# A change to a kernel

A Trainium2 kernel in raw Bass. Each change is traced through the code before it is run; then its result is given, and at the end why.

## The inputs

From the reference program:

~~~python
D_MODEL = 1024
BATCH = 1
SEQ = 256
DEPTH = 2
PL_DIM = 256
N_EVEN = (DEPTH + 1) // 2
N_ODD = DEPTH // 2
CONV_A_WIDTH = D_MODEL
CONV_A_KERNEL = 3
GDN_HEADS = 8
GDN_HEAD_DIM = 128
GDN_WIDTH = GDN_HEADS * GDN_HEAD_DIM
GDN_CONV_KERNEL = 4
GDN_CHUNK = 64
HGRN_HEAD_DIM = 128
HGRN_WIDTH = 2 * D_MODEL
HGRN_HEADS = HGRN_WIDTH // HGRN_HEAD_DIM
HGRN_CHUNK = 32
EVEN_IN = 4 * CONV_A_WIDTH + 4 * GDN_WIDTH + 2 * GDN_HEADS
EVEN_MIX = CONV_A_WIDTH + GDN_WIDTH
ODD_IN = 4 * HGRN_WIDTH
ODD_MIX = HGRN_WIDTH
DEEPNORM_ALPHA = (2.0 * DEPTH) ** 0.25
DEEPNORM_BETA = (8.0 * DEPTH) ** -0.25
NORM_EPS = 1e-5
DEPTH_2 = 1
N_MIXERS = 3
RMS_EPS = 1e-6
BLOCK = 128
NEG = -1e30
SWA_HEAD_DIM = 64
SWA_HEADS = D_MODEL // SWA_HEAD_DIM
SWA_KV_HEADS = SWA_HEADS // 8
SWA_GROUP = SWA_HEADS // SWA_KV_HEADS
WINDOW = 128
SB_HEAD_DIM = 64
SB_HEADS = D_MODEL // SB_HEAD_DIM
RET_QK_DIM = 256
RET_HEADS = D_MODEL // RET_QK_DIM
RET_V_DIM = 2 * RET_QK_DIM
D_FF = 4 * D_MODEL
def setup_inputs(seed=0):
    out = dict(first_inputs(seed))
    for name, value in second_inputs(seed + 1).items():
        if name != "x":
            out[name + "_2"] = value
    return out
def setup_inputs(seed=0):
    import zlib
    import numpy as np
    out = dict(_drawn_inputs(seed))
    spreads = {}
    factors = {'gdn_norm_g': 8.0,
     'lower_bounds': 8.0,
     'hgrn_norm_g': 8.0,
     'attn_norm_2': 6.432,
     'mlp_norm_2': 9.416,
     'final_norm_2': 8.113,
     'swa_sinks_2': 8.0}
    for name, (base, spread) in spreads.items():
        noise = np.random.default_rng([zlib.crc32(name.encode()), seed]).standard_normal(out[name].shape)
        drawn = base * np.exp(spread * noise) if base else spread * noise
        out[name] = __import__('jax').numpy.asarray(drawn.astype(out[name].dtype))
    for name, factor in factors.items():
        out[name] = (out[name] * factor).astype(out[name].dtype)
    return out
~~~

## The kernel

This version passes the check below. Parts that the changes do not touch are left out, as marked.

~~~python
from contextlib import ExitStack
import concourse.bass as bass
from concourse import mybir
F32 = mybir.dt.float32
F32R = mybir.dt.float32r
I32 = mybir.dt.int32
ALU = mybir.AluOpType
ACT = mybir.ActivationFunctionType
AX_X = mybir.AxisListType.X
P = 128
T = 256
NT = T // P
D = 1024
KT = D // P
# ... lines 15 to 29 left out
LEVELS = [1, 2, 4, 8, 16, 32, 64]
# ... lines 31 to 35 left out
TABLE = TAIL + KT * 16
C_ID, C_UPTO, C_AFTER, C_ONES = 0, P, 2 * P, 3 * P
C_NEG = 4 * P
C_NEG1T = C_NEG + 6 * 64
# ... lines 40 to 42 left out
C_ALL = C_DIST + 3 * P + 1
# ... lines 44 to 62 left out
        first = [(name, c, 0, half) for c in range(2) for half in range(2)]
# ... lines 64 to 77 left out
for _n, (_name, _i, _g, _half) in enumerate(LOADS):
# ... lines 79 to 102 left out
    BEFORE[_g] = _used[PAIR[_g]]
    _used[PAIR[_g]] += 1
    _last = PAIR[_g]
# ... lines 106 to 113 stand in the diff
def pe_step(half, s, g):
    return half * len(PE_STEPS) + PE_STEPS.index((s, g)) + 1
def dve_step(half, s, g):
    return half * len(DVE_STEPS) + DVE_STEPS.index((s, g)) + 1
# ... lines 118 to 121 left out
def build(nc, a, units, x_turned, p_turned, table, consts, out):
    with ExitStack() as ctx:
        def sem(name):
            return ctx.enter_context(nc.semaphore(name))
        def sb(name, shape, dt=F32, stack=ctx):
            return stack.enter_context(nc.sbuf_tensor(name, shape, dt))
# ... lines 128 to 130 left out
        con = sb("con", [P, C_ALL])
        columns = sb("columns", [P, TABLE])
        colA = columns[:, 0:STACK_A]
        colB = columns[:, STACK_A:STACK_A + STACK_B]
        gate_rows = columns[:, GATE_ROWS:GATE_ROWS + 2 * GH].rearrange("p (r h) -> p r h", r=2)
        sink_row = columns[:, SINKS:SINKS + AH]
        tail_w = columns[:, TAIL:TABLE].rearrange("p (k c) -> p k c", k=KT)
# ... lines 138 to 143 left out
        ctx.enter_context(nc.sbuf_tensor("quarter_ahead", [P, (192 - used) % 256 // 4], F32))
        x_hi = sb("x_hi", [P, KT, T], F32R)
        x_lo = sb("x_lo", [P, KT, T], F32R)
        rsum = sb("rsum", [P, 2, 4])
        ctx.enter_context(nc.sbuf_tensor("in_step", [P, 8], F32))
# ... lines 149 to 157 left out
        yb_hi = sb("yb_hi", [P, GH, T], F32R)
        yb_lo = sb("yb_lo", [P, GH, T], F32R)
        ident = con[:, C_ID:C_ID + P]
# ... lines 161 to 168 stand in the diff
        nslope = con[:, C_DIST + 3 * P:C_DIST + 3 * P + 1]
        with ExitStack() as ph:
            vT = sb("vT", [P, GH, T], stack=ph)
# ... lines 172 to 180 left out
            EL = sb("EL", [P, 2, 4 * P], stack=ph)
            AT = sb("AT", [P, 2, 4 * P], stack=ph)
            LT = sb("LT", [P, 2, 4 * P], stack=ph)
            XN = sb("XN", [P, 2, 4 * P], stack=ph)
            XT = sb("XT", [P, 2, 4 * P], stack=ph)
# ... lines 186 to 188 left out
            o_gated = (KX[:, 0, :], XT[:, 1, :])
# ... lines 190 to 225 left out
        low_banks = ctx.enter_context(nc.psum_tensor("bank01", [P, 1024], F32))
        SB = [low_banks[:, 0:512], low_banks[:, 512:1024]]
# ... lines 228 to 241 left out
        consts_loaded = sem("consts_loaded")
# ... lines 243 to 271 left out
        h_copied = sem("h_copied")
        ya_u = sem("ya_u")
        ya_tap = sem("ya_tap")
# ... lines 275 to 280 stand in the diff
        gdn_exp = sem("gdn_exp")
        gdn_squares = sem("gdn_squares")
        gdn_level = sem("gdn_level")
# ... lines 284 to 352 left out
        vec_chain, act_chain = sem("vec_chain"), sem("act_chain")
# ... lines 354 to 363 left out
        block = ctx.enter_context(nc.Block())
        @block.sync
        def _(sp):
# ... lines 367 to 371 left out
            for u in range(1, SPLITS):
# ... lines 373 to 380 left out
                if u == 2:
                    sp.dma_start(columns[:, :], table).then_inc(columns_loaded, 16)
                if u == 3:
                    sp.dma_start(con[:, 0:C_NEG], consts[:, 0:C_NEG]).then_inc(rest_loaded, 16)
# ... lines 385 to 424 left out
        def _(pe):
# ... lines 426 to 563 left out
            def gd_dense(n):
# ... lines 565 to 571 left out
                wide_unit(half, pair_of(group, p)[1 if part in ("gd_q", "gd_z") else 0], x_hi, x_lo).then_inc(split_used, 1)
# ... lines 573 to 586 left out
            def unit(g_buf, u):
                return g_buf[:, u * P:(u + 1) * P]
            def block(g_buf, u, b, first=0):
                return g_buf[64 * b:64 * b + 64, first + u * 64:first + (u + 1) * 64]
            def even_odd(ap, s, which):
                return ap.rearrange("p (m t r) -> p m t r", t=2, r=s)[:, :, which, :]
            def crossed(g, s, h, b):
                pair, side = h // 2, h % 2
# ... lines 595 to 601 stand in the diff
                    pe.wait_ge(gdn_vector, dve_step(half, s - 1, g))
# ... lines 603 to 609 stand in the diff
                        continue
                    A, B = SB[2 * g], SB[2 * g + 1]
                    tok = slice(g * P, (g + 1) * P)
# ... lines 613 to 619 left out
                    elif s == 1:
                        pe.wait_ge(conv_silu, 3 * (2 * half + 1) + 2)
                        pe.wait_ge(gdn_vector, dve_step(half, 0, g))
                    elif s == 3:
                        pe.wait_ge(conv_silu, 3 * (2 * half + 2))
                        pe.wait_ge(gdn_vector, dve_step(half, 2, g))
                    elif s < 17:
                        pe.wait_ge(gdn_vector, dve_step(half, s - 1, g))
                    elif s == 17:
                        pe.wait_ge(gdn_vector, dve_step(half, 16, 0))
                    elif s == 18:
                        pe.wait_ge(gdn_vector, dve_step(half, 17, 0))
                    elif s == 19:
# ... lines 633 to 635 left out
                    for u, h in enumerate(heads):
                        o = slice(u * P, (u + 1) * P)
                        if s == 0:
                            pe.matmul(A[:, o], upto, unit(GAF[:, g, :], u), start=True, stop=True)
                            last = pe.matmul(B[:, o], unit(GAF[:, g, :], u), upto, start=True, stop=True)
                        elif s == 1:
                            pe.matmul(A[:, o], kT[:, h, tok], kT[:, h, tok], start=True, stop=True)
                            last = pe.matmul(B[:, o], kT[:, h, tok], qT[:, h, tok], start=True, stop=True)
                        elif s == 2:
                            last = pe.transpose(A[:, o], unit(EL[:, g, :], u), ident)
                            if g == 1:
                                last = pe.matmul(B[:, o], gt[:, 5, 1, h:h + 1].broadcast_to([P, P]), upto, start=True, stop=True)
                        elif s == 3:
                            pe.transpose(A[:, o], kT[:, h, tok], ident)
                            last = pe.transpose(B[:, o], vT[:, h, tok], ident)
# ... lines 651 to 664 stand in the diff
                        elif s == 16 and g == 0:
                            last = pe.matmul(A[:, o], unit(XT[:, 0, :], u), unit(VB[:, 0, :], u), start=True, stop=True)
                        elif s == 16:
                            last = pe.matmul(A[:, o], unit(KX[:, 1, :], u), unit(XT[:, 1, :], u), start=True, stop=True)
                        elif s == 17:
                            last = pe.matmul(B[:, o], unit(KX[:, 0, :], u), unit(XN[:, 0, :], u), start=True, stop=True)
                        elif s == 18:
                            pe.matmul(A[:, o], unit(XT[:, 1, :], u), unit(VB[:, 1, :], u), start=True, stop=False)
                            last = pe.matmul(A[:, o], unit(LT[:, 1, :], u), unit(LT[:, 0, :], u), start=False, stop=True)
                    if s == 14:
                        last.then_inc(gdn_level, 1)
                        for u in range(4):
                            for b in range(2):
                                last = pe.matmul(block(B, u, b), block(XN[:, g, :], u, b), ident64[64 * b:64 * b + 64, :], start=True, stop=True)
                    if s == 19:
                        for j in range(2):
                            u = 2 * g + j
                            pe.matmul(A[:, j * T:j * T + P], unit(XN[:, 0, :], u), unit(AT[:, 0, :], u), start=True, stop=True)
                            pe.matmul(A[:, j * T + P:(j + 1) * T], unit(LT[:, 0, :], u), unit(QD, u), start=True, stop=False)
                            last = pe.matmul(A[:, j * T + P:(j + 1) * T], unit(XN[:, 1, :], u), unit(AT[:, 1, :], u), start=False, stop=True)
                    if s == 20:
                        last = pe.matmul(B[:, :], ones, EL[:, g, :], start=True, stop=True)
                    last.then_inc(gdn_products, 1)
# ... lines 688 to 830 left out
            def q_unit(quarter, half):
# ... lines 832 to 839 left out
                wide_unit(half, bank, x_hi, x_lo).then_inc(split_used, 1)
# ... lines 841 to 893 left out
            first = at["unit"]
            at["unit"] += 4
            for t, c, q in ((0, 0, 2), (1, 0, 2), (0, 0, 3), (1, 0, 3), (0, 1, 2), (0, 1, 3), (1, 1, 2), (1, 1, 3)):
# ... lines 897 to 900 left out
                elif q == 3:
# ... lines 902 to 908 left out
            for c in range(8):
                for q in range(4):
                    if c == 0:
                        pe.wait_ge(mlp_ready, 2 * (q // 2) + 2)
                    dense_feature("up", c, q, x_hi, x_lo)
                    if c == 0 and q == 0:
                        mlp_transposes(1, 1)
# ... lines 916 to 921 stand in the diff
                ah, al = act_tiles(ch)
                wh, wl = unit_ready(u)
                for kk in range(SPLK):
# ... lines 925 to 936 left out
            first = at["unit"]
# ... lines 938 to 958 left out
        def _(act):
            raised = {}
            at = {"unit": 0}
            def link(ins, sem_=act_chain):
                ins.then_inc(sem_, 1)
                settle(sem_)
            def settle(sem_):
                raised[id(sem_)] = raised.get(id(sem_), 0) + 1
                act.wait_ge(sem_, raised[id(sem_)])
# ... lines 968 to 971 left out
            def split_until(end):
                while at["unit"] < min(end, SPLITS):
# ... lines 974 to 979 left out
                    act.activation(whi[:, u % NSPL, first:], unit_slot(u)[:, first:], ACT.Copy).then_inc(hi_done, 1)
# ... lines 981 to 986 left out
            def x_high(b):
                act.activation(x_hi[:, 2 * b:2 * b + 2, :], x_first[:, 2 * b:2 * b + 2, :], ACT.Copy).then_inc(xhi_done, 1)
                settle(xhi_done)
            def take_p(layer):
                act.wait_ge(p_loaded, 16 * (layer + 1))
                act.activation(p_hi[:, :, :], ptk[:, :, :], ACT.Copy).then_inc(p_hi_done, 1)
                settle(p_hi_done)
            def load_rows(layer):
                act.dma_start(ptk[:, :, :], p_turned[layer]).then_inc(p_loaded, 16)
                act.dma_start(gb[:, 0, :], a["ln_g"][layer:layer + 1, :].broadcast_to([P, D])).then_inc(norm_rows, 16)
                act.dma_start(gb[:, 1, :], a["ln_b"][layer:layer + 1, :].broadcast_to([P, D])).then_inc(norm_rows, 16)
# ... lines 998 to 1007 left out
            act.activation(whi[:, 0, 0:SPLK * COLS // 2], unit_slot(0)[:, 0:SPLK * COLS // 2], ACT.Copy).then_inc(first_hi, 1)
# ... lines 1009 to 1015 left out
            def gates():
                act.wait_ge(tail_turned, 1)
                act.activation(gt[:, 0:2, :, :].rearrange("p s t h -> p t s h"),
                    SB[1][:, T:T + 32].rearrange("p (t s h) -> p t s h", t=2, s=2), ACT.Copy).then_inc(tail_copied, 1)
# ... lines 1020 to 1064 left out
            def gdn(half, s):
                for g in range(2):
                    A, B = SB[2 * g], SB[2 * g + 1]
                    if s == 0:
                        act.wait_ge(gdn_products, pe_step(half, 0, g))
                        link(act.activation(A[:, :], A[:, :], ACT.Exp))
                        act.activation(B[:, :], B[:, :], ACT.Exp).then_inc(gdn_exp, 1)
                        settle(gdn_exp)
                    if s == 2 and g == 1:
                        act.wait_ge(gdn_products, pe_step(half, 2, 1))
                        act.activation(B[:, :], B[:, :], ACT.Exp).then_inc(gdn_exp, 1)
                        settle(gdn_exp)
                    if s == 18:
                        act.wait_ge(gdn_vector, dve_step(half, 17, 0))
                        hh = 4 * half + 2 * g
                        link(act.activation(B[:, :].rearrange("p (h t) -> p h t", h=2), qT[:, hh:hh + 2, :], ACT.Square,
                                            scale=(EPS * P * Q_SPREAD) ** 0.5))
                    if s == 19:
                        act.wait_ge(gdn_products, pe_step(half, 19, g))
                        act.activation(EL[:, g, :], A[:, :], ACT.Square).then_inc(gdn_squares, 1)
                        settle(gdn_squares)
                    if s == 20:
                        act.wait_ge(gdn_products, pe_step(half, 20, g))
                        link(act.activation(B[:, :], B[:, :], ACT.Ln, scale=1.0 / P, bias=EPS * Q_SPREAD * 1e-6))
                        act.activation(B[:, :], B[:, :], ACT.Exp, scale=-0.5).then_inc(gdn_rstd, 1)
                        settle(gdn_rstd)
                if s == 20:
                    for g in range(2):
                        act.wait_ge(gdn_vector, dve_step(half, 20, g))
                        hh = 4 * half + 2 * g
                        act.activation(yb_hi[:, hh:hh + 2, :], VB[:, g, :].rearrange("p (h t) -> p h t", h=2), ACT.Copy).then_inc(gdn_hi, 1)
                        settle(gdn_hi)
            def ya(j):
                group_ready("hcbz", j)
                bank = pair_of("hcbz", j)
                if j > 0:
                    act.wait_ge(ya_u, j)
                act.activation(hs[:, :], bank[0][:, 0:T], ACT.Copy).then_inc(h_copied, 1)
# ... lines 1103 to 1108 stand in the diff
                    act.wait_ge(ya_done, j)
                w = CONV_A + 2 * 8 + j
                act.activation(yf[:, :], pair_of("hcbz", j)[0][:, T:2 * T], ACT.Identity, scale=colB[:, w:w + 1]).then_inc(ya_tap, 1)
                settle(ya_tap)
            def ya_high(j):
                act.wait_ge(ya_done, j + 1)
                act.activation(ya_hi[:, j, :], pair_of("hcbz", j)[1][:, 0:T], ACT.Copy).then_inc(ya_hi_done, 1)
                settle(ya_hi_done)
            for n in range(GD_STEPS):
# ... lines 1118 to 1131 left out
                if n == 8:
                    act.dma_start(con[:, C_NEG:C_PICK], consts[:, C_NEG:C_PICK]).then_inc(consts_loaded, 16)
                if n == 40:
                    act.dma_start(con[:, C_PICK:], consts[:, C_PICK:]).then_inc(consts_loaded, 16)
                if n == 7:
                    act.activation(tail_hi[:, :, :], tail_w[:, :, :], ACT.Copy).then_inc(tail_split, 1)
                    settle(tail_split)
                if n == 9:
                    act.wait_ge(tail_out, 1)
                    act.activation(hs[0:16, :], SB[1][0:16, 0:T], ACT.Copy).then_inc(tail_rows, 1)
# ... lines 1142 to 1147 stand in the diff
                        ya(j)
                    if r == 5:
                        ya_first(j)
# ... lines 1151 to 1155 left out
                if n + 1 in GDN_FIRST:
                    tables(LOG_TABLES)
                    if n + 1 == GDN_FIRST[0]:
                        act.wait_ge(gate_sums, 1)
# ... lines 1160 to 1165 stand in the diff
                        settle(lb_exp)
                if n in GDN_AT:
# ... lines 1168 to 1174 stand in the diff
                act.wait_ge(ln_mean, 2 * layer + t + 1)
                link(act.activation(mv[:, t, 2:3], mv[:, t, 1:2], ACT.Ln, bias=EPS))
                act.activation(mv[:, t, 2:3], mv[:, t, 2:3], ACT.Exp, scale=-0.5).then_inc(ln_rstd, 1)
                settle(ln_rstd)
            def ln_high(layer, t):
                for c in range(2):
                    act.wait_ge(ln_turned, part_count(layer, t, c))
                    act.activation(ya_hi[:, 4 * c:4 * c + 4, t * P:(t + 1) * P], pair_of(OUT[layer], c)[t][:, :].rearrange("p (k t) -> p k t", k=4),
                        ACT.Copy).then_inc(ln_hi, 1)
# ... lines 1184 to 1194 left out
            def x2_high(layer, c, t):
# ... lines 1196 to 1200 left out
                act.activation(x_hi[:, 4 * c:4 * c + 4, tok], bank[:, :].rearrange("p (k t) -> p k t", k=4), ACT.Copy).then_inc(x2_hi, 1)
# ... lines 1202 to 1247 left out
            def hg_move(p, n):
# ... lines 1249 to 1252 left out
                act.activation(ranked(p, n + 1)[:, :, :, 0:s], hw[:, n % 2, :].rearrange("p (m b c) -> p m b c", b=2, c=8 * s)[:, :, :, 0:s],
                               ACT.Copy).then_inc(hg_moved, 1)
                settle(hg_moved)
            def hg_value(p):
# ... lines 1257 to 1259 left out
                act.activation(vtok[:, p % 2, :], pair_of("vz", p)[0][:, :], ACT.Copy).then_inc(hg_v, 1)
# ... lines 1261 to 1268 left out
            def hg_squares(p):
# ... lines 1270 to 1276 left out
                act.activation(sq_hi[:, :], sqo[:, :], ACT.Copy).then_inc(hg_sq_high, 1)
# ... lines 1278 to 1285 left out
            def hg_high(p):
                act.wait_ge(hg_y, p + 1)
                hi = (ya_hi, yb_hi)[p // 4]
                act.activation(hi[:, 2 * (p % 4):2 * (p % 4) + 2, :], SB[3][:, :].rearrange("p (h t) -> p h t", h=2), ACT.Copy).then_inc(hg_hi, 1)
# ... lines 1290 to 1319 left out
            act.dma_start(gb[:, 0, :], a["final_norm_2"].rearrange("(o n) -> o n", o=1).broadcast_to([P, D])).then_inc(norm_rows, 16)
            split_until(ATT_FIRST + 6 + AHEAD)
            def sinks(t):
                rows = lg[:, t % 3, :].rearrange("p (h c) -> p h c", h=2)[:, :, P:2 * P + 2:P + 1]
                act.activation(rows, sink_row[:, 2 * t:2 * t + 2].unsqueeze(2).broadcast_to([P, 2, 2]), ACT.Copy, scale=-1.0).then_inc(att_sink, 1)
# ... lines 1325 to 1327 left out
            for t in range(11):
# ... lines 1329 to 1340 left out
                if t >= 3:
                    act.wait_ge(att_o, t - 2)
                    act.activation(ya_hi[:, t - 3, :], SB[(t - 3) % 2][:, 0:T], ACT.Copy).then_inc(att_hi, 1)
# ... lines 1344 to 1346 left out
            def mlp_high(c, t):
                act.wait_ge(mlp_gained, 2 * c + t + 1)
                bank, tok = pair_of("o_att", c)[t], slice(t * P, (t + 1) * P)
                act.activation(x_hi[:, 4 * c:4 * c + 4, tok], bank[:, :].rearrange("p (k t) -> p k t", k=4), ACT.Copy).then_inc(mlp_hi, 1)
# ... lines 1351 to 1360 left out
            for c in range(8):
                split_until(FIRST_SPLIT[("up", c, 0)] + 4 + AHEAD)
                bank = pair_of("up", c)
                for b in range(2):
                    act.wait_ge(relu_done, 2 * c + b + 1)
                    link(act.activation(bank[b][:, :], bank[b][:, :], ACT.Square))
                    act.activation(act_tiles(c)[0][:, 2 * b:2 * b + 2, :], bank[b][:, :].rearrange("p (k t) -> p k t", k=2), ACT.Copy).then_inc(a_hi_done, 1)
# ... lines 1368 to 1379 left out
        def _(vec):
            raised = {}
            def link(ins, sem_=vec_chain):
                ins.then_inc(sem_, 1)
                settle(sem_)
            def settle(sem_):
                raised[id(sem_)] = raised.get(id(sem_), 0) + 1
                vec.wait_ge(sem_, raised[id(sem_)])
# ... lines 1388 to 1394 left out
            def x_low(b):
                vec.wait_ge(xhi_done, b + 1)
                two = slice(2 * b, 2 * b + 2)
                vec.tensor_tensor(x_lo[:, two, :], x_first[:, two, :], x_hi[:, two, :].bitcast(F32), ALU.subtract).then_inc(x_ready, 1)
# ... lines 1399 to 1416 left out
            def gates():
# ... lines 1418 to 1426 left out
                vec.scalar_tensor_tensor(gt[:, 5, :, :], gt[:, 5, :, :], -1.0,
                    gate_rows[:, 0, :].unsqueeze(1).broadcast_to([P, NT, GH]), ALU.mult, ALU.mult).then_inc(gates_ready, 1)
# ... lines 1429 to 1431 left out
            def four(ap):
                return ap.rearrange("p (u c) -> p u c", u=4)
# ... lines 1434 to 1468 left out
            def gate_factors(half):
                hh = slice(4 * half, 4 * half + 4)
                vec.wait_ge(k_norms, half + 1)
                link(vec.tensor_tensor(gt[:, 3, :, hh], gt[:, 2, :, hh], kn[:, 2, :, hh], ALU.mult))
                link(vec.tensor_tensor(gt[:, 8, :, hh], gt[:, 2, :, hh], kn[:, 3, :, hh], ALU.mult))
                link(vec.tensor_tensor(gt[:, 7, 1, hh], gt[:, 6, 1, hh], gt[:, 8, 1, hh], ALU.mult))
            def all64(m, rows=slice(0, P)):
                return m[rows].unsqueeze(1).broadcast_to([rows.stop - rows.start, 4, 64])
            def blocks(ap, first=0):
                return ap[:, first:first + 256].rearrange("p (u c) -> p u c", u=4)
            def banks(g):
                return (low_banks, high_banks)[g][:, :].rearrange("p (d c) -> p d c", d=2)
            def columns(ap, s, which):
                return ap.rearrange("p (n t r) -> p n t r", t=2, r=s)[:, :, which, :]
            def gdn(half, s):
                for g in range(2):
                    if (s, g) not in DVE_STEPS:
                        continue
                    if s == 14:
                        vec.wait_ge(gdn_level, 2 * half + g + 1)
                    else:
                        vec.wait_ge(gdn_products, pe_step(half, s, g))
                    A, B = SB[2 * g], SB[2 * g + 1]
                    if s == 0:
                        vec.wait_ge(gdn_exp, 3 * half + g + 1)
                        link(vec.tensor_tensor(four(EL[:, g, :]), four(A[:, :]), heads(g, 8, half), ALU.mult))
# ... lines 1495 to 1501 stand in the diff
                        if g == 1:
                            vec.wait_ge(gdn_exp, 3 * half + 3)
                            link(vec.tensor_tensor(four(QD), qT[:, 4 * half:4 * half + 4, P:T], four(B[:, :]), ALU.mult))
                        upper, lower = slice(0, 64), slice(64, P)
                        link(vec.tensor_copy(LT[upper, g, :].rearrange("p (h u c) -> p h u c", h=2, u=4),
# ... lines 1507 to 1517 stand in the diff
                        vec.tensor_tensor(four(VB[:, g, :]), four(B[:, :]), heads(g, 3, half), ALU.mult).then_inc(gdn_vector, 1)
                        settle(gdn_vector)
                    elif s == 15:
                        vec.tensor_copy(four(XT[0:64, g, :])[:, :, 64:P], blocks(B[0:64, :])).then_inc(gdn_vector, 1)
# ... lines 1522 to 1558 stand in the diff
                    elif s == 16:
                        vec.tensor_scalar(LT[:, 1, :], A[:, :], -1.0, None, ALU.mult).then_inc(gdn_vector, 1)
                        settle(gdn_vector)
                    elif s == 17:
                        vec.tensor_copy(LT[:, 0, :], B[:, :]).then_inc(gdn_vector, 1)
                        settle(gdn_vector)
                    elif s == 18:
                        vec.tensor_copy(XN[:, 1, :], A[:, :]).then_inc(gdn_vector, 1)
                        settle(gdn_vector)
                    elif s == 19:
                        vec.wait_ge(gdn_squares, 2 * half + g + 1)
                        link(vec.tensor_tensor(EL[:, g, :], B[:, :], EL[:, g, :], ALU.add), gdn_both)
                        vec.wait_ge(z_gain, 2 * half + g + 1)
                        hh = 4 * half + 2 * g
                        vec.scalar_tensor_tensor(o_gated[g].rearrange("p (h t) -> p h t", h=2), A[:, :].rearrange("p (h t) -> p h t", h=2),
                            colB[:, GDNG:GDNG + 1], szb[:, hh:hh + 2, :], ALU.mult, ALU.mult).then_inc(gdn_vector, 1)
                        settle(gdn_vector)
                    elif s == 20:
                        vec.wait_ge(gdn_rstd, 2 * half + g + 1)
                        vec.tensor_tensor(VB[:, g, :], B[:, :], o_gated[g], ALU.mult).then_inc(gdn_vector, 1)
# ... lines 1579 to 1606 left out
            for n in range(GD_STEPS):
                if n == GDN_FIRST[0]:
                    vec.wait_ge(consts_loaded, 16)
# ... lines 1610 to 1616 left out
                if n == GDN_FIRST[0] + 8:
                    gate_products(1)
                if n == GDN_FIRST[0] + 16:
                    bound_parts()
                if n == GDN_FIRST[1] + 8:
                    bounds()
                for p in range(GH // 2):
                    r = n - 8 * p
                    if r == 6:
                        take_k_sums(p)
                    if 2 <= r < 8:
# ... lines 1628 to 1633 stand in the diff
                        ya(j)
                    if r == 5:
# ... lines 1636 to 1646 stand in the diff
                vec.tensor_tensor(p_lo[:, :, :], ptk[:, :, :], p_hi[:, :, :].bitcast(F32), ALU.subtract).then_inc(p_ready, 1)
                settle(p_ready)
            def part_stats(c, i):
                link(vec.bn_stats(stats[:, i, c, :], xtok[:, i, c * COLS:(c + 1) * COLS]))
            def row_stats(squares):
                for i in range(NT):
                    link(vec.bn_aggr(mv[:, i, 0:2], stats[:, i, :, :].rearrange("p c s -> p (c s)")), mean_done if i and not squares else vec_chain)
                if squares:
                    link(vec.tensor_tensor(mv[:, :, 3:4], mv[:, :, 0:1], mv[:, :, 0:1], ALU.mult))
                    vec.tensor_tensor(mv[:, :, 1:2], mv[:, :, 1:2], mv[:, :, 3:4], ALU.add).then_inc(mean_done, 1)
                    settle(mean_done)
            def out_residual(layer, t):
                if layer == 0 and t == 0:
                    vec.wait_ge(tokens_loaded, 16)
                for c in range(2):
# ... lines 1662 to 1666 left out
                    link(vec.scalar_tensor_tensor(bank[:, :], xtok[:, t, cols], ALPHA, bank[:, :], ALU.mult, ALU.add))
# ... lines 1668 to 1758 left out
            def hg_diagonal(p):
# ... lines 1760 to 1762 left out
                for b in range(2):
                    rows = slice(64 * b, 64 * b + 64)
                    mask = ident[rows, rows].unsqueeze(1).broadcast_to([64, 4, 64]).bitcast(I32)
                    link(vec.copy_predicated(four(AA[rows, p % 2, :])[:, :, rows], mask, SB[1][rows, 0:256].rearrange("p (u c) -> p u c", u=4)),
                         hg_picked if b else vec_chain)
            def hg_blocks(p, n):
# ... lines 1769 to 1789 left out
                for b in range(2):
# ... lines 1791 to 1793 left out
                    mask = pick[s][rows, cols].rearrange("p (m c) -> p m c", c=6 * s).unsqueeze(1).broadcast_to([64, 4, 16 // s, 6 * s])
# ... lines 1795 to 1819 left out
            vec.wait_ge(consts_loaded, 32)
# ... lines 1821 to 1869 left out
            vec.scalar_tensor_tensor(ka[:, :, :], bank[0][:, :].rearrange("p (k t) -> p k t", k=2), nslope,
                root[:, :].unsqueeze(1).broadcast_to([P, 2, T]), ALU.mult, ALU.mult).then_inc(att_in, 1)
# ... lines 1872 to 1928 left out
            def o_residual(c, t):
# ... lines 1930 to 1934 left out
                vec.tensor_tensor(o, o, pair_of("o_att", c)[t][:, :], ALU.add).then_inc(r_done, 1)
# ... lines 1936 to 1966 left out
            for c in range(8):
                group_ready("up", c)
                bank = pair_of("up", c)
                for b in range(2):
                    tiles = bank[b][:, :].rearrange("p (k t) -> p k t", k=2)
                    vec.scalar_tensor_tensor(tiles, tiles, 0.0, root[:, :].unsqueeze(1).broadcast_to([P, 2, T]), ALU.max, ALU.mult).then_inc(relu_done, 1)
# ... lines 1973 to 1981 left out
            def end_square(i, parts):
                link(vec.bn_aggr(mv[:, i, 0:2], parts.rearrange("p c s -> p (c s)")))
                vec.scalar_tensor_tensor(mv[:, i, 1:2], mv[:, i, 0:1], mv[:, i, 0:1], mv[:, i, 1:2], ALU.mult, ALU.add).then_inc(mean_done, 1)
# ... lines 1985 to 1999 left out
            link(vec.tensor_tensor(o, o, pair_of("down", 0)[1][:, :], ALU.add), end_sum)
# ... lines 2001 to 2004 left out
            link(vec.tensor_tensor(o, o, pair_of("down", 1)[1][:, :], ALU.add))
            for b in range(2):
                vec.wait_ge(down_part, 5 + b)
                cols = slice(COLS + b * T, COLS + (b + 1) * T)
                link(vec.tensor_tensor(xtok[:, 1, cols], xtok[:, 1, cols], SB[b][:, 0:T], ALU.add), end_sum)
# ... lines 2010 to 2015 left out
def shape_constants():
    import numpy as np
    i, j = np.arange(P)[:, None], np.arange(P)[None, :]
    out = np.zeros((P, C_ALL), np.float32)
    out[:, C_ID:C_ID + P] = i == j
    out[:, C_UPTO:C_UPTO + P] = i <= j
    out[:, C_AFTER:C_AFTER + P] = i > j
# ... lines 2023 to 2030 stand in the diff
        block = np.arange(P) // s % 4
        rows = np.stack([block == b for b in (0, 0, 0, 1, 2, 1)], 1)
        mask = (same[:, :, None] & rows[:, None, :])[:, :, :, None].repeat(s, 3)
        out[:, C_PICK + 192 * n:C_PICK + 192 * (n + 1)] = mask.reshape(P, 192)
    key = np.arange(2 * P)[None, :]
    dist = P + i - key
    out[:, C_DIST:C_DIST + 2 * P] = np.where((dist >= 0) & (dist < P), dist, 1e30)
    out[:, C_DIST + 2 * P:C_DIST + 3 * P] = out[:, C_DIST + P:C_DIST + 2 * P]
    out[:, C_DIST + 3 * P] = np.where(np.arange(P) < 64, -2.0 ** (8.0 / AH), -2.0 ** (16.0 / AH))
    return out
def unit_layout(a, entry, part):
    import numpy as np
    name, i, g, half = entry
# ... lines 2044 to 2054 left out
    if name == "hcbz":
        w = a["w_in_even"][0][k0:k0 + SPLK * P]
        return tiles(np.concatenate([w[:, s * D + i * P:s * D + (i + 1) * P] for s in range(4)], 1))
# ... lines 2058 to 2109 left out
~~~

## The check

Each version is built for the chip and then run in the instruction-level simulator with its race detector on. The run must end, and the outputs must be finite and agree with the reference within bounds. A version can fail by a data race, a semaphore race, a deadlock, NaN or inf, wrong values, a read of memory that it has not written, or a refusal by the build. The simulator fills memory that was never written with NaN and refuses most reads of bytes that still belong to an earlier tile.

## Change 1, to the kernel above

~~~diff
--- before.py
+++ after.py
@@ -106,8 +106,8 @@
 TURNED = {g: i + 1 for i, g in enumerate(g for g in GROUPS if g not in UNITS_DONE)}
 GSTEPS = 21
 GDN_FIRST = (17, 44)
-GDN_BEHIND = [0, 1, 2, 4, 6] + list(range(7, 19)) + [19, 20, 22, 24]
-GDN_AT = {GDN_FIRST[half] + n: (half, s) for half in range(2) for s, n in enumerate(GDN_BEHIND)}
+GDN_BEHIND = [first + list(range(7, 20)) + [20, 22, last] for first, last in (([0, 1, 2, 4, 6], 25), ([0, 1, 2, 4, 6], 24))]
+GDN_AT = {GDN_FIRST[half] + n: (half, s) for half in range(2) for s, n in enumerate(GDN_BEHIND[half])}
 Q_SPREAD = 128.0
 PE_STEPS = [(s, g) for s in range(GSTEPS) for g in range(2) if (s, g) not in ((17, 1), (18, 0))]
 DVE_STEPS = PE_STEPS
@@ -161,8 +161,8 @@
         upto = con[:, C_UPTO:C_UPTO + P]
         after = con[:, C_AFTER:C_AFTER + P]
         ones = con[:, C_ONES:C_ONES + P]
-        neg = {s: con[:, C_NEG + i * 64:C_NEG + (i + 1) * 64] for i, s in enumerate(LEVELS[:6])}
-        neg1t = con[:, C_NEG1T:C_NEG1T + 64]
+        low = {s: con[:, C_NEG + i * 64:C_NEG + (i + 1) * 64] for i, s in enumerate(LEVELS[:6])}
+        low1 = low[1].bitcast(I32)
         ident64 = con[:, C_BLOCK:C_BLOCK + 64]
         pick = {s: con[:, C_PICK + 192 * i:C_PICK + 192 * (i + 1)].bitcast(I32) for i, s in enumerate((1, 4, 16))}
         dist = con[:, C_DIST:C_DIST + 3 * P]
@@ -275,6 +275,7 @@
         ya_done = sem("ya_done")
         ya_hi_done = sem("ya_hi_done")
         ya_ready = sem("ya_ready")
+        unit_blocks = sem("unit_blocks")
         gdn_gates = sem("gdn_gates")
         gdn_products = sem("gdn_products")
         gdn_vector = sem("gdn_vector")
@@ -595,7 +596,7 @@
                 across = int(side != b)
                 if s % 2 == 0:
                     return pe.matmul(block(SB[2 * g + across], pair, side), block(LT[:, g, :], h, b), block(XN[:, g, :], h, b), start=True, stop=True)
-                return pe.matmul(SB[2 * g + side][64 * b:64 * b + 64, pair * 32:(pair + 1) * 32], block(EL[:, g, :], 2 * pair + b, side, 256),
+                return pe.matmul(SB[2 * g + side][64 * b:64 * b + 64, pair * 32:(pair + 1) * 32], block(XN[:, g, :], 2 * pair + b, side, 256),
                                  even_odd(block(EL[:, g, :], 2 * across + pair, side), LEVELS[(s - 5) // 2 + 1], 0), start=True, stop=True)
             def turned_inverse(half, s):
                 for g in range(2):
@@ -603,7 +604,7 @@
                     for pair in range(2):
                         pe.transpose(unit(SB[2 * g], 2 + pair), unit(XN[:, g, :], pair), ident)
             def gdn(half, s):
-                if s in (6, 8, 10, 12):
+                if s in (4, 6, 8, 10, 12):
                     turned_inverse(half, s)
                 for g in range(2):
                     if (s, g) not in PE_STEPS:
@@ -651,14 +652,7 @@
                         elif s == 14:
                             last = pe.matmul(block(A, u, 1), block(LT[:, g, :], u, 0, 256), block(XN[:, g, :], u, 0), start=True, stop=True)
                         elif s == 15:
-                            last = pe.matmul(block(B, u, 0), block(EL[:, g, :], u, 1), block(EL[:, g, :], u, 1, 256), start=True, stop=True)
-                        elif s == 4:
-                            for b in range(2):
-                                last = pe.matmul(block(A, u, b), block(LT[:, g, :], u, b), block(XN[:, g, :], u, b), start=True, stop=True)
-                        elif s == 5:
-                            for b in range(2):
-                                last = pe.matmul(B[64 * b:64 * b + 64, u * 32:(u + 1) * 32], block(EL[:, g, :], u, b, 256),
-                                                 even_odd(block(EL[:, g, :], u, b), LEVELS[1], 0), start=True, stop=True)
+                            last = pe.matmul(block(B, u, 0), block(EL[:, g, :], u, 1), unit(XT[:, g, :], u)[64:P, 64:P], start=True, stop=True)
                         elif s < 14:
                             for h, b in ((2 * (u % 2), u // 2), (2 * (u % 2) + 1, 1 - u // 2)):
                                 last = crossed(g, s, h, b)
@@ -916,6 +910,7 @@
                 if c == 0:
                     pe.wait_ge(rstd_done, 2)
                     root_row()
+                    pe.matmul(SB[2][:, :], x_hi[:, 0, 0:P], x_hi[:, 0:2, :], start=True, stop=True)
             def down_unit(u, c, chunk, tiles, last=False):
                 ch = chunk // 2
                 pe.wait_ge(a_ready, chunk + 1)
@@ -1103,6 +1098,13 @@
                 settle(h_copied)
                 act.activation(bank[1][:, T:2 * T], bank[1][:, T:2 * T], ACT.Silu).then_inc(h_copied, 1)
                 settle(h_copied)
+            def blank(half):
+                act.wait_ge(consts_loaded, 16)
+                if half:
+                    act.wait_ge(gdn_products, pe_step(0, 19, 1))
+                act.activation(XN[:, :, 0:256].rearrange("p g (u c) -> p g u c", c=64),
+                               ident64.unsqueeze(1).unsqueeze(1).broadcast_to([P, 2, 4, 64]), ACT.Copy).then_inc(unit_blocks, 1)
+                settle(unit_blocks)
             def ya_first(j):
                 act.wait_ge(ya_u, j + 1)
                 if j > 0:
@@ -1142,6 +1144,8 @@
                     settle(tail_rows)
                 if n == 12:
                     gates()
+                if n == GDN_FIRST[1]:
+                    gdn(1, 0)
                 for j in range(KT):
                     r = n - FIRST_YA - 4 * j
                     if r == 4:
@@ -1160,6 +1164,7 @@
                         act.activation(gt[:, 6, :, :], SB[3][:, 0:2 * GH].rearrange("p (t h) -> p t h", t=2), ACT.Exp).then_inc(gate_exp, 1)
                         settle(gate_exp)
                     key_norms(GDN_FIRST.index(n + 1))
+                    blank(GDN_FIRST.index(n + 1))
                     if n + 1 == GDN_FIRST[1]:
                         act.wait_ge(lb_diff, 1)
                         act.activation(lbc[:, 0:2, :], lbc[:, 0:2, :], ACT.Exp).then_inc(lb_exp, 1)
@@ -1168,7 +1173,8 @@
                     half, s = GDN_AT[n]
                     if s in (0, 20):
                         tables(LOG_TABLES)
-                    gdn(half, s)
+                    if n != GDN_FIRST[1]:
+                        gdn(half, s)
                     if s in (2, 20):
                         tables(SILU_TABLES)
             def tile_rstd(layer, t):
@@ -1495,7 +1501,7 @@
                         vec.tensor_tensor(four(AT[:, g, :]), four(B[:, :]), all4(upto), ALU.mult).then_inc(gdn_vector, 1)
                         settle(gdn_vector)
                     elif s == 1:
-                        link(vec.tensor_tensor(EL[:, g, :], A[:, :], EL[:, g, :], ALU.mult))
+                        link(vec.scalar_tensor_tensor(EL[:, g, :], A[:, :], -1.0, EL[:, g, :], ALU.mult, ALU.mult))
                         vec.tensor_tensor(AT[:, g, :], B[:, :], AT[:, g, :], ALU.mult).then_inc(gdn_vector, 1)
                         settle(gdn_vector)
                     elif s == 2:
@@ -1507,11 +1513,9 @@
                                              A[upper, :].rearrange("p (u h c) -> p h u c", u=4, h=2)))
                         vec.tensor_copy(blocks(LT[lower, g, :]), four(A[lower, :])[:, :, 64:P]).then_inc(gdn_vector, 1)
                         settle(gdn_vector)
-                        link(vec.tensor_tensor(blocks(XN[upper, g, :]), four(EL[upper, g, :])[:, :, 0:64], all64(neg[1], upper), ALU.mult))
-                        link(vec.tensor_tensor(blocks(XN[lower, g, :]), four(EL[lower, g, :])[:, :, 64:P], all64(neg[1], lower), ALU.mult))
-                        link(vec.tensor_tensor(blocks(XN[:, g, :]), blocks(XN[:, g, :]), all64(ident64), ALU.add))
-                        link(vec.tensor_tensor(blocks(EL[:, g, :], 256), blocks(LT[:, g, :]), all64(neg1t), ALU.mult))
-                        link(vec.tensor_tensor(blocks(EL[:, g, :], 256), blocks(EL[:, g, :], 256), all64(ident64), ALU.add))
+                        vec.wait_ge(unit_blocks, half + 1)
+                        link(vec.copy_predicated(blocks(XN[upper, g, :]), all64(low1, upper), four(EL[upper, g, :])[:, :, 0:64]))
+                        link(vec.copy_predicated(blocks(XN[lower, g, :]), all64(low1, lower), four(EL[lower, g, :])[:, :, 64:P]))
                         link(vec.memset(four(XT[lower, g, :])[:, :, 0:64], 0.0))
                     elif s == 3:
                         link(vec.tensor_tensor(four(KX[:, g, :]), four(A[:, :]), heads(g, 6 + g, half), ALU.mult))
@@ -1522,37 +1526,29 @@
                         settle(gdn_vector)
                     elif s < 16:
                         lv = LEVELS[(s - 4) // 2 + 1]
-                        if s == 4:
-                            vec.tensor_tensor(blocks(EL[:, g, :]), blocks(A), all64(neg[lv]), ALU.mult).then_inc(gdn_vector, 1)
-                            settle(gdn_vector)
-                        elif s % 2 == 0:
+                        if s % 2 == 0:
                             if s == 14:
-                                link(vec.tensor_scalar(EL[64:P, g, 0:256], A[64:P, 0:256], -1.0, None, ALU.mult))
+                                link(vec.tensor_copy(EL[64:P, g, 0:256], A[64:P, 0:256]))
                             else:
                                 both = banks(g)[:, :, 0:128].rearrange("p d (i c) -> p d i c", i=2)
-                                mask = all64(neg[lv]).rearrange("p (d i) c -> p d i c", d=2)
+                                mask = all64(low[lv]).rearrange("p (d i) c -> p d i c", d=2)
                                 link(vec.tensor_tensor(EL[:, g, 0:256].rearrange("p (d i c) -> p d i c", d=2, i=2), both, mask, ALU.mult))
                             if s == 14:
                                 vec.wait_ge(gdn_products, pe_step(half, s, g))
-                            if s == 14:
-                                vec.tensor_copy(EL[:, g, 256:512], B[:, 0:256]).then_inc(gdn_vector, 1)
-                            elif s == 6:
-                                vec.tensor_copy(EL[:, g, 256:512], A[:, 256:512]).then_inc(gdn_vector, 1)
+                                vec.tensor_copy(four(XT[64:P, g, :])[:, :, 64:P], blocks(B[64:P, :])).then_inc(gdn_vector, 1)
+                                settle(gdn_vector)
+                                link(vec.tensor_copy(four(XT[0:64, g, :])[:, :, 0:64], blocks(B[0:64, :])))
+                                continue
+                            if s == 4:
+                                vec.tensor_copy(XN[:, g, 256:512], A[:, 256:512]).then_inc(gdn_vector, 1)
                             else:
-                                vec.tensor_copy(columns(EL[:, g, 256:512], lv // 2, 1), columns(A[:, 256:512], lv // 2, 1)).then_inc(gdn_vector, 1)
+                                vec.tensor_copy(columns(XN[:, g, 256:512], lv // 2, 1), columns(A[:, 256:512], lv // 2, 1)).then_inc(gdn_vector, 1)
                             settle(gdn_vector)
-                            if s == 14:
-                                link(vec.tensor_copy(four(XT[0:64, g, :])[:, :, 0:64], blocks(EL[0:64, g, :], 256)))
-                                link(vec.tensor_copy(four(XT[64:P, g, :])[:, :, 64:P], blocks(EL[64:P, g, :], 256)))
-                        elif s > 5:
+                        else:
                             for side in range(2):
                                 o = XN[:, g, 0:256].rearrange("p (i e m t r) -> p i e m t r", i=2, e=2, t=2, r=lv)[:, :, side, :, 0, :]
                                 got = banks(g)[:, side, 0:64].rearrange("p (i m r) -> p i m r", i=2, r=lv)
                                 link(vec.tensor_tensor(o, got, o, ALU.add), gdn_vector if side else vec_chain)
-                        else:
-                            o = columns(XN[:, g, 0:256], lv, 0)
-                            vec.tensor_tensor(o, B[:, 0:128].rearrange("p (n r) -> p n r", r=lv), o, ALU.add).then_inc(gdn_vector, 1)
-                            settle(gdn_vector)
                     elif s == 16 and g == 0:
                         vec.tensor_copy(XN[:, 0, :], A[:, :]).then_inc(gdn_vector, 1)
                         settle(gdn_vector)
@@ -1628,6 +1624,9 @@
                         conv(p, "kqv"[(r - 2) // 2], r % 2)
                 if n == 12:
                     gates()
+                if n == GDN_FIRST[1]:
+                    gate_factors(1)
+                    gdn(1, 0)
                 for j in range(KT):
                     r = n - FIRST_YA - 4 * j
                     if r == 4:
@@ -1636,11 +1635,11 @@
                         ya_conv(j)
                     if r == 6:
                         ya_low(j)
-                if n in GDN_FIRST:
-                    gate_factors(GDN_FIRST.index(n))
+                if n == GDN_FIRST[0]:
+                    gate_factors(0)
                 if n - 1 in GDN_AT and GDN_AT[n - 1][1] == 20:
                     gdn_low(GDN_AT[n - 1][0])
-                if n in GDN_AT:
+                if n in GDN_AT and n != GDN_FIRST[1]:
                     gdn(*GDN_AT[n])
             def take_p(layer):
                 vec.wait_ge(p_hi_done, layer + 1)
@@ -2023,8 +2022,8 @@
     out[:, C_ONES:C_ONES + P] = 1
     r, c = i % 64, j[:, 0:64]
     for n, s in enumerate(LEVELS[:6]):
-        out[:, C_NEG + n * 64:C_NEG + (n + 1) * 64] = np.where((r // s % 2 == 1) & (c // s == r // s - 1), -1, 0)
-    out[:, C_NEG1T:C_NEG1T + 64] = np.where((c % 2 == 1) & (r == c - 1), -1, 0)
+        out[:, C_NEG + n * 64:C_NEG + (n + 1) * 64] = np.where((r // s % 2 == 1) & (c // s == r // s - 1), 1, 0)
+    out[:, C_NEG1T:C_NEG1T + 64] = np.where((c % 2 == 1) & (r == c - 1), 1, 0)
     out[:, C_BLOCK:C_BLOCK + 64] = r == c
     for n, s in enumerate((1, 4, 16)):
         same = np.arange(P)[:, None] // (4 * s) == np.arange(P // (4 * s))[None, :]
~~~

### Trace

1. The diff, in order.
 - `GDN_BEHIND` becomes a list per half; half 0 has its last step at 25 and half 1 at 24.
 - `neg` becomes `low`, `neg1t` goes and `low1` is an I32 view of `low[1]`; the constants flip from -1 to 1.
 - A new semaphore `unit_blocks`.
 - `crossed`, odd s: lhsT comes from `XN[..., 256:512]` instead of `EL`.
 - `turned_inverse` also runs at s=4; the separate PE branches for s=4 and s=5 go.
 - PE s=15: rhs is now `XT[64:P, 64:P]` of the unit.
 - A new matmul into `SB[2]` after `root_row()`.
 - ACT `blank(half)` writes `XN[:, :, 0:256]`; `gdn(1, 0)` moves earlier in step 44 on ACT.
 - Vector s=1 negates `EL`; s=2 builds `XN` by `copy_predicated`; s=4, s=5 and the even steps up to 14 are rewritten, with s=14 reading `B` directly.
 - Vector `gate_factors(1)` and `gdn(1, 0)` move earlier in step 44.

2. Schedule. Half 0 is 0,1,2,4,6, then 7..19, then 20,22,25: 5+13+3 = 21 entries, equal to `GSTEPS`. s=4 has offset 6, s=14 has 16, s=15 has 17, s=17 has 19, s=19 has 22. Half 0's s=20 falls at n=42 instead of 41, and `gdn_low(0)` at 43, still before 44. Half 1 ends at 68 as before. No key of `GDN_AT` collides.

3. `blank`. Who writes `ident64` before it is read? ACT issues `con[:, C_NEG:C_PICK]` at n=8 and `blank(0)` at n=16 waits for `consts_loaded` 16. The line defining `C_BLOCK` is left out; its place in that range cannot be confirmed. The second increment of 16 is issued at n=40, after ACT itself has seen 16, so it cannot stand in for the first. `blank(1)` at n=43 waits for `pe_step(0, 19, 1)`; the last PE reads of `XN` in half 0 are `unit(XN[:, 0, :], u)` and `unit(XN[:, 1, :], u)` at s=19, covered by that value. Vector's last write, s=18 into `XN[:, 1, :]`, precedes them through the PE wait. The shape [P,2,4,64] matches on both sides. Vector waits for `unit_blocks` at half+1 before overwriting, so this ordering is closed.

4. Signs. `EL` is now -L, so `LT` (its transpose) is -L^T. At s=2, identity plus the predicated copy of -L under level 1 gives the first inverse, the same as mask -1 times L plus identity. The mask is 1.0 seen as I32, nonzero. Middle level s=6: LT gives -L times X and the mask is now +1, the same product as before. s=14: the product -L21 X1 is copied without the former factor -1. s=15: (-L21 X1)^T times X2^T is the transpose of -X2 L21 X1. The values agree.

5. s=4 and s=5. `turned_inverse(half, 4)` waits for `dve_step(half, 3, g)`; Vector's `XN` writes at s=2 are linked before its s=3 increment, so they are covered. The transposes fill `A[:, 256:512]`, and `crossed` fills columns 0:128 of `A` and `B`. Vector's s=3 reads of `A` and `B` finish with the VB increment, so both banks are free. Vector s=4 copies all of `A[:, 256:512]` to `XN[:, g, 256:512]` before its increment; s=5 reads it as lhsT. From s=6 only `columns(..., lv // 2, 1)` are refreshed: lv=4 gives width 2, exactly the columns that s=5 altered in the transposed matrix. s=12, lv=32, gives width 16 in the same way. No unwritten bytes appear.

6. s=14 on Vector. After the `EL[64:P]` copy and the wait for `pe_step(half, 14, g)`, the lines are `vec.tensor_copy(four(XT[64:P, g, :])[:, :, 64:P], blocks(B[64:P, :])).then_inc(gdn_vector, 1)`, `settle(gdn_vector)`, then `link(vec.tensor_copy(four(XT[0:64, g, :])[:, :, 0:64], blocks(B[0:64, :])))`. The last one reads `B` partitions 0:64, columns 0:256, after `gdn_vector` has been raised. Formerly that copy read `EL[0:64, g, 256:512]`, in SBUF, filled by the very instruction that incremented.

7. Does anything hold PE off those bytes? PE at s=15 takes the branch `elif s < 17: pe.wait_ge(gdn_vector, dve_step(half, s - 1, g))`, that is `dve_step(half, 14, g)`, the count raised by the first copy. It then issues `pe.matmul(block(B, u, 0), ...)`. `block(B, u, 0)` is `B[0:64, u*64:(u+1)*64]`; for u=0..3 that is partitions 0:64, columns 0:256: the same bytes, same bank and both quadrants. For half 0, g=0 these are `SB[1]` and value `dve_step(0, 14, 0)`. The late copy increments only `vec_chain`, which Vector alone is shown waiting on. The gap of one step (n=33 to 34) is no order. Could dense work at 34 wait for something Vector raises after the copy? Those lines are left out, but the printed wait that guards this write is too early by one instruction. The same holds for g=1 (`SB[3]`) and for half 1 at n=60/61. The Trainium skill's PSUM page says that TensorE writing and VectorE reading one bank and quadrant together collide and are not arbitrated, so this is a conflict as well as a hazard.

8. The `XT` rhs. `XT[64:P, 64:P]` is written by the incrementing copy, so PE's operand at s=15 is ready. The late `XT[0:64]` copy precedes Vector's s=15 increment, so s=16 sees it.

9. Step 44. `gate_factors(1)` waits for `k_norms` 2, which `key_norms(1)` on ACT at n=43 should raise. ACT's `gdn(1, 0)` now precedes `ya` and waits for PE's s=0; PE's dense loop is left out, and no printed line makes PE's s=0 need `ya` of the same step. The Exp table set was chosen at n=43.

10. The extra matmul into `SB[2]` has legal shapes ([128,128] by 512 columns, one bank). Its neighbouring readers of `SB[2]` are left out, so nothing is charged to it.

11. The arithmetic, masks and `XN` hand-overs hold. The deciding place is s=14: Vector still reads `B[0:64, 0:256]` after releasing PE, and PE s=15 overwrites those bytes. It recurs for each g and half and comes before any output is formed. The race detector is expected to report an unordered PSUM read and write. The remaining doubt is an unseen wait in the dense steps.

Verdict before the run: it fails with a data race (chance of passing: 9 in 100).

### Result

The version failed with a data race.

~~~text
PsumBankConflict: PSUM bank conflict (core 0): PE WRITE(bank01) and the earlier DVE READ(bank01) both use PSUM bank 5, partitions 0-31, and nothing orders them: the earlier instruction is DVE instruction #166 and engine PE is only synchronized with DVE instructions through #165.
Prior Instruction I-11515 : DVE TensorCopy wait:S[gdn_vector]>=29 out=[dt.float32@XT_set:[[1024, 64], [128, 4], [1, 64]]] in=[dt.float32@bank01_set+512:[[1024, 64], [1, 256]]]  update:S[vec_chain]++1
Current Instruction I-2861 :  PE Matmult wait:S[gdn_vector]>=29 out=[dt.float32@bank01_set+512:[[1024, 64], [1, 64]]] in=[dt.float32@XT_set+65600:[[1024, 64], [1, 64]], dt.float32@EL_set+65536:[[1024, 64], [1, 64]]] start_tensor_calc=True stop_tensor_calc=True tile_size=(64, 64) tile_position=(64, 0) 
~~~

## Trying a fix

Step 7 found this. `dve_step(0, 14, 0)` is 29; the `XT[0:64]` copy, DVE #166, raises only `vec_chain`, while PE's s=15 write to `bank01_set+512` is synchronized through #165. Both `B` reads must finish before `gdn_vector` rises; the shared code covers every g and half.

~~~diff
--- before.py
+++ after.py
@@ -1536,7 +1536,7 @@
                             if s == 14:
                                 vec.wait_ge(gdn_products, pe_step(half, s, g))
+                                link(vec.tensor_copy(four(XT[0:64, g, :])[:, :, 0:64], blocks(B[0:64, :])))
                                 vec.tensor_copy(four(XT[64:P, g, :])[:, :, 64:P], blocks(B[64:P, :])).then_inc(gdn_vector, 1)
                                 settle(gdn_vector)
-                                link(vec.tensor_copy(four(XT[0:64, g, :])[:, :, 0:64], blocks(B[0:64, :])))
                                 continue
                             if s == 4:
~~~

The linked copy of `B[0:64]` now completes before the copy that raises `gdn_vector`, so PE's s=15 wait covers both reads. The increment total stays the same, both `XT` destinations are disjoint, and the wait for `pe_step(half, 14, g)` still precedes both. No new storage or count arises. The remaining risk is a second fault hidden by the first, in the moved step 44 work, in `blank`, or at the added `SB[2]` matmul, whose neighbours are left out. Chance of passing: 87 in 100.

The patched version passed the check.

The pass confirms that, with both reads of `B` ahead of the increment, PE at s == 15 is ordered behind them; no second fault showed in the simulator, and the patched version was not run on a chip. The patch cures the fault and keeps the change's direct reads. A separate count raised by that copy, with a PE wait for it before the s == 15 products, would also serve.

## Why change 1 failed

The deciding rule is the code's own wait: where one count alone hands a PSUM bank back to TensorE, it has to be raised after the last read of the quadrants of that bank that TensorE writes next. Before the change one instruction read all of `B[:, 0:256]` into `EL` and raised `gdn_vector` itself; the two later copies read SBUF. A run on a chip could go wrong: the Trainium skill's PSUM page says such accesses to one bank and quadrant are not arbitrated and can return wrong data.

The trace in hindsight. The verdict before the run was right. Step 7 decided it and holds, with step 6 supplying the two copies; the message confirms the overlap for the first quadrant of `SB[1]`.

Steps 3, 7, 9 and 10 rested partly on left-out lines: where `C_BLOCK` lies, the dense waits, the order at step 44 and the neighbours of `SB[2]`. The reported conflict settles the dense-wait doubt, since nothing orders the pair. What the other three concern stays in the patched version, which passed, so it did no harm in the simulator. The recurrence for g = 1 and half 1 follows from the same code, but no run showed it as a separate failure.

To carry over. When a change makes a copy read a PSUM bank directly instead of an SBUF copy, check that TensorE's next write to the quadrants read there is ordered after the last of those reads, by the count it already waits for or by another, and not only after the first of several.
